# A change to a kernel

A Trainium2 kernel in raw Bass. Each change is traced through the code before it is run; then its result is given, and at the end why.

## The inputs

From the reference program:

~~~python
D_MODEL = 1024
BATCH = 1
SEQ = 256
DEPTH = 2
ROPE_THETA = 10000.0
NORM_EPS = 1e-6
QBLK = 128
NEG = -1e30
A_HEADS = 6
A_HEAD_DIM = 64
A_CONFIGS = ((128, 1), (512, 4), (2048, 16))
B_HEADS = 6
B_NOPE = 64
B_ROPE = 32
B_V = 64
B_Q_LORA = 384
B_KV_LORA = 128
C_HEADS = 4
C_QK = 32
C_V = 2 * C_QK
C_SUBLN_EPS = 1e-5
A_WIDTH = A_HEADS * A_HEAD_DIM
B_WIDTH = B_HEADS * B_V
C_WIDTH = C_HEADS * C_V
MIX_WIDTH = A_WIDTH + B_WIDTH + C_WIDTH
IN_SPLITS = (A_WIDTH, A_WIDTH, A_WIDTH,
             B_Q_LORA, B_KV_LORA, B_ROPE,
             C_HEADS * 2 * C_QK, C_HEADS * 2 * C_QK, C_WIDTH)
IN_COLS = int(sum(IN_SPLITS))
D_FF = 4 * D_MODEL
DEPTH_2 = 4
N_MIXERS = 3
N_RET = len(range(0, DEPTH_2, N_MIXERS))
N_CF = len(range(1, DEPTH_2, N_MIXERS))
N_SC = len(range(2, DEPTH_2, N_MIXERS))
RET_HEADS = 4
RET_DK = D_MODEL // RET_HEADS
RET_VDIM = 2 * D_MODEL
RET_DV = RET_VDIM // RET_HEADS
RET_CHUNK = 128
RET_IN = 2 * D_MODEL + 2 * RET_VDIM
ROPE_BASE = 10000.0
def setup_inputs(seed=0):
    out = dict(first_inputs(seed))
    for name, value in second_inputs(seed + 1).items():
        if name != "x":
            out[name + "_2"] = value
    return out
def setup_inputs(seed=0):
    import zlib
    import numpy as np
    out = dict(_drawn_inputs(seed))
    spreads = {}
    factors = {'mla_q_norm_g': 7.759,
     'mla_kv_norm_g': 3.167,
     'cf_b_pw1_2': 6.71,
     'cf_b_dw_2': 3.241,
     'cf_ln_b_2': 7.594,
     'cf_b_pw2_2': 4.181}
    for name, (base, spread) in spreads.items():
        noise = np.random.default_rng([zlib.crc32(name.encode()), seed]).standard_normal(out[name].shape)
        drawn = base * np.exp(spread * noise) if base else spread * noise
        out[name] = jnp.asarray(drawn.astype(out[name].dtype))
    for name, factor in factors.items():
        out[name] = (out[name] * factor).astype(out[name].dtype)
    return out
~~~

## The kernel

This version passes the check below. Parts that the changes do not touch are left out, as marked.

~~~python
from contextlib import ExitStack
import math
import concourse.bass as bass
from concourse import mybir
F32 = mybir.dt.float32
F32R = mybir.dt.float32r
I32 = mybir.dt.int32
ALU = mybir.AluOpType
ACT = mybir.ActivationFunctionType
AX = mybir.AxisListType
P = 128
D = 1024
S = 256
NT = S // P
KC = D // P
FF = 4 * D
DEPTH1, DEPTH2 = 2, 4
AH, AD = 6, 64
BH, BN, BR, BV = 6, 64, 32, 64
BQ, BKV = 384, 128
CH, CQ, CV = 4, 32, 64
# ... lines 22 to 35 left out
RING = 4
Z_LEN, TAP_SETS = 284, 8
Z_ACT = ((0, 0), (1, 0), (2, 1), (3, 1), (0, 2), (1, 3))
AHEAD = 3
TW = 2048
# ... lines 41 to 67 left out
ALL = "attn mlp1 mlpf mlp2 ret cf sc"
# ... lines 69 to 73 left out
        self.index = index
        self.tile0 = sum(TILES[k] for k, _ in SECTIONS[:index])
        self.tiles = TILES[self.kind]
    def slot(self, c):
        return (self.tile0 + c) % RING
# ... lines 79 to 82 left out
        self.sem = sem
        self.base = [sum(incs.get(k, 0) for k, _ in SECTIONS[:i]) for i in range(len(SECTIONS) + 1)]
    def at(self, sec, n):
        v = n + self.base[sec.index]
        return max(v, 0) if isinstance(v, int) else v
class Chain:
    def __init__(self, eng, sem):
        self.eng, self.sem, self.n = eng, sem, 0
# ... lines 91 to 97 left out
def build(nc, a, out):
    ctx = ExitStack()
    with ctx:
        def sb(name, shape, dt=F32):
            return ctx.enter_context(nc.sbuf_tensor(name, shape, dt))
        def sem(name):
            return ctx.enter_context(nc.semaphore(name))
        w_raw = sb("w_raw", [P, RING, TW])
        w_hi = sb("w_hi", [P, RING, TW], F32R)
        w_lo = sb("w_lo", [P, RING, TW], F32R)
        x = sb("x_res", [P, NT, D])
        xT = sb("xT", [P, KC, 2, S], F32R)
        xT_h, xT_l = xT[:, :, 0, :], xT[:, :, 1, :]
# ... lines 111 to 115 left out
        ident = sb("ident", [P, P])
        rope = sb("rope", [P, NT, 96])
        masks = sb("masks", [P, 2, 384])
# ... lines 119 to 121 left out
        lam_rows = sb("lam_rows", [P, DEPTH1, 4 * CQ])
        sub_g = sb("sub_g", [P, DEPTH1, CV])
        st = sb("st", [P, 120])
        pos_i = sb("pos_i", [P, NT], I32)
        z_even = sb("z_even", [P, 4, 2, Z_LEN])
        first_g = sb("first_g", [P, KC])
        ps = ctx.enter_context(nc.psum_tensor("ps", [P, 8, 512], F32))
# ... lines 129 to 137 left out
        tmp, tmp2 = region(15360, 1024), region(0, 1024)
        rows = region(11072, 1024)
        s_ang, s_n, s_r, s_inv = region(8000, NT, 128), region(8256, NT, 128), region(8512, NT, 128), region(8768, 128)
# ... lines 141 to 195 left out
        mhalf = sb("mhalf", [P, 8])
        raw_in = [sem(f"raw_in{i}") for i in range(RING)]
        hi_ready = [sem(f"hi_ready{i}") for i in range(RING)]
        lo_ready = [sem(f"lo_ready{i}") for i in range(RING)]
        used = [sem(f"used{i}") for i in range(RING)]
# ... lines 201 to 208 left out
        xT_ready = Stage(sem("xT_ready"), times(8, ALL))
        xT_hi = Stage(sem("xT_hi"), times(16, ALL))
# ... lines 211 to 273 left out
        conv_e = Stage(sem("conv_e"), {"cf": KC})
        conv_a = Stage(sem("conv_a"), {"cf": KC})
        conv_T = Stage(sem("conv_T"), {"cf": 3})
        silu_done = Stage(sem("silu_done"), {"cf": 4})
        bias_in = Stage(sem("bias_in"), {"cf": 16})
        hh_ready = Stage(sem("hh_ready"), {"cf": 4})
# ... lines 280 to 286 stand in the diff
        angle_ready, sin_ready, lam_sum, lam_exp = sem("angle_ready"), sem("sin_ready"), sem("lam_sum"), sem("lam_exp")
        halves_ready = sem("halves_ready")
        vec_step, pool_step, act_step = sem("vec_step"), sem("pool_step"), sem("act_step")
        stored = sem("stored")
        sections = [Section(i) for i in range(len(SECTIONS))]
        pairs = [(sections[i - 1] if i else None, sec) for i, sec in enumerate(sections)]
# ... lines 293 to 299 stand in the diff
        def norm_gain(sec, c):
            return first_g[:, c:c + 1] if sec.index == 0 else gain(*norm_of(sec), c)
        def before_cf(sec):
            return sec.index + 1 < len(sections) and sections[sec.index + 1].kind == "cf"
# ... lines 304 to 356 left out
        def row_load(name, src, n=D):
# ... lines 358 to 360 left out
        row_loads = [row_load("ln1", a["ln1_g"]), row_load("ln2", a["ln2_g"]),
# ... lines 362 to 366 left out
        def tiles_of(sec):
# ... lines 368 to 403 left out
            elif sec.kind == "sc":
                w = a["sc_w_in_2"][0].rearrange("(c p) n -> p c n", p=P)
                outs = list(down_tiles(a["sc_w_out_2"][0], D))
                for n in range(16):
                    if n in SC_OUT:
                        yield outs[SC_OUT.index(n)]
# ... lines 410 to 418 left out
        def _(sp):
            def load(sec, c, view):
                slot = sec.slot(c)
                sp.wait_ge(lo_ready[slot], sec.fill(c))
# ... lines 423 to 433 stand in the diff
                sp.dma_start(out[0, t * P:(t + 1) * P, :], x[:, t, :]).then_inc(stored, 16)
            sp.wait_ge(stored, 16 * NT)
        @block.tensor
        def _(pe):
            def tile_ready(sec, c):
                slot = sec.slot(c)
                pe.wait_ge(lo_ready[slot], sec.fill(c) + 1)
                return slot
            def three(dst, lh, ll, rh, rl, start, stop):
                pe.matmul(dst, lh, rh, start=start, stop=False)
                pe.matmul(dst, lh, rl, start=False, stop=False)
                return pe.matmul(dst, ll, rh, start=False, stop=stop)
            def keep_busy(bank, n):
                for _ in range(n):
# ... lines 448 to 454 stand in the diff
                        keep_busy(*((7, 2) if t == 0 else (1, 4)))
                    if sec.kind in ("cf", "sc"):
                        pe.wait_ge(xn_ready.sem, xn_ready.at(sec, t + 1))
# ... lines 458 to 464 stand in the diff
                return sec.kind in ("cf", "sc") or (prev is not None and prev.kind == "mlpf")
            def wide_part(sec, c, t, kc, n, wsl, bank, off, start, stop):
                slot = sec.slot(c)
# ... lines 468 to 474 stand in the diff
                        for kl in range(4):
                            if t == 0 and h == 1 and kl == 2 and prev is not None and not slow_feed(prev, sec):
                                feed_x(prev, sec, 1)
                            ins = wide_part(sec, h, t, 4 * h + kl, 512, slice(kl * 512, (kl + 1) * 512), t, 0,
                                            h == 0 and kl == 0, h == 1 and kl == 3)
                        if t == 1:
                            ins.then_inc(used[sec.slot(h)], 1)
                    if t == 0 and slow_feed(prev, sec):
                        feed_x(prev, sec, 1)
            def first_ups(prev, sec):
                for t in range(NT):
                    for j in range(2):
                        tile_ready(sec, j)
# ... lines 488 to 492 left out
                        if t == 1:
                            ins.then_inc(used[sec.slot(j)], 1)
# ... lines 495 to 506 left out
            def wide(sec, c, n, h, bank0):
# ... lines 508 to 514 left out
                ins.then_inc(used[slot], 1)
            def up(sec, bank, c, between=None):
# ... lines 517 to 524 left out
                ins.then_inc(used[slot], 1)
            def up_halves(sec, k, c, between=None):
# ... lines 527 to 539 left out
                ins.then_inc(used[slot], 1)
# ... lines 541 to 548 left out
            def down(sec, k, c, first=False):
# ... lines 550 to 555 left out
                ins.then_inc(used[slot], 1)
            def last_downs(sec, k, c, then, late=False):
# ... lines 558 to 561 left out
                for i, t, h in parts:
# ... lines 563 to 568 left out
                    if t == 1 and h == 1:
                        ins.then_inc(used[slot], 1)
# ... lines 571 to 594 left out
            def attn(prev, sec, then):
                first_group(prev, sec)
                def turn_rows():
                    pe.wait_ge(rows_in, 16 * len(row_loads))
# ... lines 599 to 802 left out
            def ret(prev, sec, then):
# ... lines 804 to 840 left out
                for h in range(RH):
                    for kt in range(2):
                        for c in range(2):
                            cq, ck = 2 * h + c, 8 + 2 * h + c
                            dst = ps[:, 4 + h, 0:S] if kt == 0 else ps[:, 4 + h, S:S + P]
# ... lines 846 to 876 left out
                ins.then_inc(used[slot], 1)
# ... lines 878 to 883 left out
            def cf(prev, sec, then):
# ... lines 885 to 923 left out
                pe.wait_ge(conv_a.sem, conv_a.at(sec, KC))
# ... lines 925 to 939 left out
            def sc(prev, sec, then):
# ... lines 941 to 955 left out
                down(sec, 0, SC_OUT[0], first=True)
                ups(2)
                ups(3)
# ... lines 959 to 967 stand in the diff
                        after = sections[sec.index + 1]
                        if done == slow_feed(sec, after):
                            feed_x(sec, after, 0)
                dict(attn=attn, mlp1=mlp, mlpf=mlp, mlp2=mlp, ret=ret, cf=cf, sc=sc)[sec.kind](prev, sec, then)
        @block.scalar
        def _(act):
            def prepare(sec, c):
                if sec.tile0 + c + AHEAD >= N_TILES:
                    return
                slot, fill = sec.slot(c + AHEAD), sec.fill(c + AHEAD)
# ... lines 978 to 983 stand in the diff
                slot, fill, part = sec.slot(c + AHEAD), sec.fill(c + AHEAD), slice(i * TW // 2, (i + 1) * TW // 2)
                if i == 0:
                    act.wait_ge(raw_in[slot], fill * 16 + 16)
                    act.wait_ge(used[slot], fill)
                    act.activation(w_hi[:, slot, part], w_raw[:, slot, part], ACT.Copy)
                else:
                    act.activation(w_hi[:, slot, part], w_raw[:, slot, part], ACT.Copy).then_inc(hi_ready[slot], 1)
            def load_row(sec):
                i = sec.layer
                src = (a["final_g"].rearrange("(a n) -> a n", a=1) if sec.kind == "mlpf"
                       else a["norm_g_2"][i, 3:4] if sec.kind == "mlp2" else a["norm_g_2"][i, 1:2])
                act.dma_start(row[:], src.to_broadcast([P, D])).then_inc(row_in.sem, 16)
            def sum_added(prev, t):
                if prev.kind in POST.split():
                    for h in range(2):
                        b = 2 * t + h
                        act.wait_ge(post_sq.sem, post_sq.at(prev, b - 1))
                        if prev.kind == "cf":
                            act.wait_ge(hh_ready.sem, hh_ready.at(prev, b + 1))
                            src = chh[:, t, h * 512:(h + 1) * 512]
                        elif b < 3:
                            act.wait_ge(acc_ready.sem, acc_ready.at(prev, b + 1))
                            src = ps[:, b, :]
                        else:
                            act.wait_ge(used[prev.slot(prev.tiles - 1)], prev.fill(prev.tiles - 1) + 1)
                            src = ps[:, b, :]
                        scale = r2[:, t:t + 1] if prev.kind == "mlp2" else 1.0
                        act.activation(two(junk)[:, h, :], src, ACT.Square, scale=scale, accum_out=pss[:, b:b + 1]).then_inc(post_sq.sem, 1)
# ... lines 1012 to 1014 left out
            def sum_x(prev, sec, t):
                if prev is not None:
                    act.wait_ge(x_half.sem, x_half.at(prev, 2 * t + 2))
                act.wait_ge(ss_ready.sem, ss_ready.at(sec, t))
                act.activation(junk, x[:, t, :], ACT.Square, accum_out=ss[:, t:t + 1]).then_inc(ss_ready.sem, 1)
            def feed_x(sec, t):
# ... lines 1021 to 1027 stand in the diff
                    if t == 1 and sec is not None and sec.kind in ("cf", "sc"):
                        act.wait_ge(ss_ready.sem, ss_ready.at(sec, 1))
                    if prev is not None:
                        sum_added(prev, t)
                    if sec is None:
                        continue
# ... lines 1034 to 1039 stand in the diff
                    prepare(sec, -1)
# ... lines 1041 to 1049 stand in the diff
                if sec.kind not in ("attn", "mlp1"):
                    if prev is not None:
                        act.wait_ge(x_half.sem, x_half.at(prev, 4))
                    load_row(sec)
            def mlp(prev, sec):
                begin(prev, sec)
                for t in range(NT):
                    if t == 0:
                        act.wait_ge(wu_ready.sem, wu_ready.at(sec, 1))
                    else:
                        act.wait_ge(used[sec.slot(1)], sec.fill(1) + 1)
                    act.activation(relu[:, t, :], ps[:, t, :], ACT.Relu).then_inc(relu_done.sem, 1)
                    prepare(sec, t)
                for k in range(2):
                    act.wait_ge(uT_ready.sem, uT_ready.at(sec, k + 1))
                    act.activation(u_h[:, k, :, :].rearrange("p a b -> p (a b)"), ps[:, 4 + k, :], ACT.Copy).then_inc(feed_hi.sem, 1)
# ... lines 1066 to 1068 left out
                for k in range(2, STEPS):
                    act.wait_ge(used[sec.slot(2 * k - 2)], sec.fill(2 * k - 2) + 1)
                    act.wait_ge(sum_done.sem, sum_done.at(sec, k - 3))
                    act.activation(two(ulow[:, k % 2, :]), ps[:, up_bank(k):up_bank(k) + 2, S:2 * S], ACT.Copy).then_inc(low_sb.sem, 1)
                    prepare(sec, 2 * k - 1)
                    act.wait_ge(used[sec.slot(2 * k - 1)], sec.fill(2 * k - 1) + 1)
                    act.wait_ge(sq_done.sem, sq_done.at(sec, k + 1))
                    act.activation(u_h[:, k % 2, :, :].rearrange("p a b -> p (a b)"), sq[:, k % 2, :], ACT.Copy).then_inc(feed_hi.sem, 1)
                    prepare(sec, 2 * k)
            def evac(sec, g, n=512):
                tile = 2 * g + 3 if sec.kind == "attn" and g >= 3 else 2 * g + 1
                act.wait_ge(used[sec.slot(tile)], sec.fill(tile) + 1)
# ... lines 1081 to 1084 left out
                elif g < 8:
                    dst = rqk[:, 0, 512 * g:512 * g + 512] if g < 4 else rv[:, 0, 512 * (g - 4):512 * (g - 3)]
# ... lines 1087 to 1097 left out
            def attn(prev, sec):
# ... lines 1099 to 1116 left out
                for c in range(4):
                    act.wait_ge(lat_T.sem, lat_T.at(sec, c // 2 + 1))
                    act.activation(u_h[:, c // 2, c % 2, :], ps[:, 4 + c // 2, (c % 2) * S:(c % 2 + 1) * S], ACT.Copy,
                                   scale=gain("qn" if c < 3 else "kvn", sec.layer, c % 3)).then_inc(lat_hi.sem, 1)
# ... lines 1121 to 1124 left out
                for t in range(NT):
                    if t == 0:
                        act.wait_ge(uq_ready.sem, uq_ready.at(sec, 1))
                    else:
                        act.wait_ge(used[sec.slot(UQ)], sec.fill(UQ) + 1)
# ... lines 1130 to 1134 left out
                def block_out(m):
# ... lines 1136 to 1140 left out
                    act.activation(qkT[0:d, b % 2, :], ps[0:d, 4, :], ACT.Copy).then_inc(qkT_sb.sem, 1)
                for s in range(STAGES):
# ... lines 1143 to 1146 left out
                    if s == LATE - 1:
                        act.wait_ge(feed_T.sem, feed_T.at(sec, 1))
                        act.activation(u_h[:, 0, :, :].rearrange("p a b -> p (a b)"), ps[:, 4, :], ACT.Copy).then_inc(feed_hi.sem, 1)
                    m = map_at(s - 3)
                    if ends_set(m) and set_of(m) % 2:
# ... lines 1152 to 1155 left out
                        act.activation(pT[:, e % 3, :], ps[:, 6, 0:384], ACT.Copy).then_inc(pT_a.sem, 1)
# ... lines 1157 to 1166 left out
                    if m is not None and m >= C_MAPS and m % 2:
                        i = pv_of(set_of(m))
                        act.wait_ge(pv_ready.sem, pv_ready.at(sec, i + 1))
                        if i == CH + 5:
                            act.wait_ge(used[sec.slot(OUT_TILE)], sec.fill(OUT_TILE) + 1)
                        act.activation(pair_out(i)[0], ps[:, 7, 0:S], ACT.Copy).then_inc(feed_hi.sem, 1)
# ... lines 1173 to 1183 left out
            def ret(prev, sec):
# ... lines 1185 to 1199 left out
                for b in range(0, 8, 2):
# ... lines 1201 to 1203 left out
                    act.activation(rqkT[:, 2 * b:2 * b + 2, :].rearrange("p a b -> p (a b)"), ps[:, 4 + b % 4, :],
                                   ACT.Copy).then_inc(qk_a.sem, 1)
# ... lines 1206 to 1218 left out
                def high(k):
                    act.wait_ge(feed_T.sem, feed_T.at(sec, k + 1))
                    if k >= 2:
                        act.wait_ge(used[sec.slot(24 + k - 2)], sec.fill(24 + k - 2) + 1)
# ... lines 1223 to 1237 left out
            def cf(prev, sec):
                def conv_out(c):
                    act.wait_ge(conv_e.sem, conv_e.at(sec, c + 1))
                    act.activation(ccv[:, c, :], ps[:, c % 4, 0:S], ACT.Identity, bias=gain("bdw", 0, c)).then_inc(conv_a.sem, 1)
                begin(prev, sec)
                for t in range(NT):
                    if t == 0:
                        act.wait_ge(wu_ready.sem, wu_ready.at(sec, 1))
                    else:
                        act.wait_ge(used[sec.slot(1)], sec.fill(1) + 1)
                    act.activation(cwide[:, t, :], ps[:, t, :], ACT.Copy).then_inc(wu_sb.sem, 1)
                for j in range(4):
# ... lines 1250 to 1254 left out
                    else:
                        act.wait_ge(used[sec.slot(2 * j + 1)], sec.fill(2 * j + 1) + 1)
# ... lines 1257 to 1274 left out
                act.dma_start(cbias, a["cf_b_pw2_2"].to_broadcast([P, D])).then_inc(bias_in.sem, 16)
# ... lines 1276 to 1279 left out
                for k in range(4):
# ... lines 1281 to 1288 left out
                    if k >= 2:
                        act.wait_ge(used[sec.slot(8 + k - 2)], sec.fill(8 + k - 2) + 1)
                    act.activation(u_h[:, k % 2, :, :], csl[:, k % 2, :, :], ACT.Copy).then_inc(feed_hi.sem, 1)
                    if k >= 2:
                        prepare(sec, 7 + k)
            def sc(prev, sec):
                def high(k):
                    act.wait_ge(y_ready.sem, y_ready.at(sec, k + 1))
                    if k >= 2:
                        act.wait_ge(used[sec.slot(SC_OUT[k - 2])], sec.fill(SC_OUT[k - 2]) + 1)
                    act.activation(u_h[:, k % 2, :, :], sy[:, k % 2, :, :], ACT.Copy).then_inc(feed_hi.sem, 1)
                begin(prev, sec)
                for t in range(NT):
                    if t == 0:
                        act.wait_ge(wu_ready.sem, wu_ready.at(sec, 1))
                    else:
                        act.wait_ge(used[sec.slot(1)], sec.fill(1) + 1)
                    act.activation(swide[:, t, :], ps[:, t, :], ACT.Copy).then_inc(wu_sb.sem, 1)
                for n in range(15):
# ... lines 1308 to 1313 left out
                    if q < 2:
                        if n < 2:
                            act.wait_ge(uT_ready.sem, uT_ready.at(sec, n + 1))
                        else:
                            act.wait_ge(used[sec.slot(n)], sec.fill(n) + 1)
                        act.wait_ge(y_ready.sem, y_ready.at(sec, j - 1))
                        act.wait_ge(z_done.sem, z_done.at(sec, j - 1))
                        dst = (sgb, sgc)[q]
                        act.activation(dst[:, j % 2, :, :].rearrange("p a b -> p (a b)"), ps[:, 4 + (3 * j + q) % 4, :],
                                       ACT.Copy).then_inc(gates_sb.sem, 1)
                    if q == 0 and j > 0:
                        high(j - 1)
# ... lines 1326 to 1344 stand in the diff
        def rotate(eng, step, v, h, half, cos, sin, ra, rb):
            shape = [P, h, 2, half]
            v4 = v.rearrange("p h (a d) -> p h a d", a=2)
            ra4 = ra.rearrange("p (h a d) -> p h a d", h=h, a=2)
            rb4 = rb.rearrange("p (h a d) -> p h a d", h=h, a=2)
            eng.tensor_tensor(ra4, v4, cos.unsqueeze(1).unsqueeze(1).to_broadcast(shape), ALU.mult)
            step.link(eng.tensor_tensor(rb4, v4, sin.unsqueeze(1).unsqueeze(1).to_broadcast(shape), ALU.mult))
            eng.tensor_tensor(v4[:, :, 0, :], ra4[:, :, 0, :], rb4[:, :, 1, :], ALU.subtract)
            return eng.tensor_tensor(v4[:, :, 1, :], rb4[:, :, 0, :], ra4[:, :, 1, :], ALU.add)
        @block.gpsimd
        def _(pool):
            step = Chain(pool, pool_step)
            def rsqrt(dst, mid, src, n, scale, eps):
                step.link(pool.tensor_scalar(mid, src, scale, eps, ALU.mult, ALU.add))
                return pool.tensor_tensor(dst, mid, mhalf[:, 0:n], ALU.pow)
            def begin(prev, sec):
                for t in range(NT):
                    if prev is not None and prev.kind in POST.split():
                        pool.wait_ge(post_sum.sem, post_sum.at(prev, t + 1))
                        pool.tensor_tensor(prs[:, t:t + 1], pms[:, t:t + 1], mhalf[:, 0:1], ALU.pow).then_inc(post_rs.sem, 1)
# ... lines 1365 to 1392 left out
            def attn(sec):
# ... lines 1394 to 1396 left out
                pool.tensor_tensor(lrs, lms, mhalf[:, 0:4], ALU.pow).then_inc(lat_rs.sem, 1)
# ... lines 1398 to 1416 left out
                rsqrt(srs, sms, sss, 8, 1.0 / CV, SUB_EPS).then_inc(sub_rs.sem, 1)
# ... lines 1418 to 1426 left out
            step.link(pool.memset(mhalf[:], -0.5))
# ... lines 1428 to 1432 left out
        def _(vec):
            step = Chain(vec, vec_step)
            tt, ts, stt = vec.tensor_tensor, vec.tensor_scalar, vec.scalar_tensor_tensor
            def prepare(sec, c):
                if sec.tile0 + c + AHEAD < N_TILES:
# ... lines 1438 to 1443 stand in the diff
                    if i == 0:
                        vec.wait_ge(hi_ready[slot], sec.fill(c + AHEAD) + 1)
                        tt(w_lo[:, slot, part], w_raw[:, slot, part], w_hi[:, slot, part].bitcast(F32), ALU.subtract)
                    else:
                        tt(w_lo[:, slot, part], w_raw[:, slot, part], w_hi[:, slot, part].bitcast(F32), ALU.subtract).then_inc(lo_ready[slot], 1)
# ... lines 1449 to 1452 left out
            def add(prev, t):
                if t == 0 and prev.kind in POST.split() + ["mlpf"]:
                    vec.wait_ge(row_in.sem, row_in.at(prev, 16))
                part = (tmp, tmp2)[t]
                if prev.kind in ("mlp2", "ret", "sc"):
                    vec.wait_ge(post_sq.sem, post_sq.at(prev, 2 * t + 1))
                for h in range(2):
# ... lines 1460 to 1464 left out
                    else:
                        vec.wait_ge(used[prev.slot(prev.tiles - 1)], prev.fill(prev.tiles - 1) + 1)
                    if prev.kind == "attn":
                        tt(x[:, t, c], ps[:, b, :], x[:, t, c], ALU.add).then_inc(x_half.sem, 1)
                    elif prev.kind == "mlp1":
                        stt(x[:, t, c], ps[:, b, :], r2[:, t:t + 1], x[:, t, c], ALU.mult, ALU.add).then_inc(x_half.sem, 1)
                    elif prev.kind == "mlpf":
                        stt(x[:, t, c], ps[:, b, :], r2[:, t:t + 1], x[:, t, c], ALU.mult, ALU.add).then_inc(xf_half.sem, 1)
                    elif prev.kind == "cf":
                        tt(chh[:, t, c], ps[:, b, :], cbias[:, c], ALU.add).then_inc(hh_ready.sem, 1)
# ... lines 1475 to 1481 left out
                if prev.kind in POST.split():
# ... lines 1483 to 1486 left out
                    for h in range(2):
                        c = slice(h * 512, (h + 1) * 512)
                        stt(x[:, t, c], part[:, c], prs[:, t:t + 1], x[:, t, c], ALU.mult, ALU.add).then_inc(x_half.sem, 1)
                if prev.kind == "mlpf":
                    vec.wait_ge(xf_half.sem, xf_half.at(prev, 2 * t + 2))
                    vec.wait_ge(fin_rs.sem, fin_rs.at(prev, t + 1))
                    for h in range(2):
                        c = slice(h * 512, (h + 1) * 512)
                        stt(x[:, t, c], x[:, t, c], frs[:, t:t + 1], row[:, c], ALU.mult, ALU.mult).then_inc(x_half.sem, 1)
            def feed_x(sec, t):
# ... lines 1497 to 1503 stand in the diff
                    if prev is not None:
                        add(prev, t)
                    if sec is None:
                        continue
                    if sec.kind in ("cf", "sc"):
                        vec.wait_ge(x_half.sem, x_half.at(prev, 2 * t + 2))
# ... lines 1510 to 1515 stand in the diff
                def low(k):
                    vec.wait_ge(feed_hi.sem, feed_hi.at(sec, k + 1))
                    src = ps[:, 4 + k, :] if k < 2 else sq[:, k % 2, :]
                    tt(u_l[:, k % 2, :, :].rearrange("p a b -> p (a b)"), src,
                       u_h[:, k % 2, :, :].rearrange("p a b -> p (a b)").bitcast(F32), ALU.subtract).then_inc(feed_lo.sem, 1)
                begin(prev, sec)
                for t in range(NT):
                    vec.wait_ge(relu_done.sem, relu_done.at(sec, t + 1))
                    stt(usq[:, t, :], ps[:, t, :], 0.0, relu[:, t, :], ALU.max, ALU.mult).then_inc(sq_done.sem, 1)
# ... lines 1525 to 1540 left out
                for k in range(2, STEPS):
                    vec.wait_ge(low_sb.sem, low_sb.at(sec, k - 1))
                    tt(two(uadd[:, k % 2, :]), ps[:, up_bank(k):up_bank(k) + 2, 0:S], two(ulow[:, k % 2, :]), ALU.add).then_inc(sum_done.sem, 1)
                    vec.wait_ge(sum_done.sem, sum_done.at(sec, k - 1))
                    vec.wait_ge(feed_lo.sem, feed_lo.at(sec, k - 1))
                    stt(sq[:, k % 2, :], uadd[:, k % 2, :], 0.0, uadd[:, k % 2, :], ALU.max, ALU.mult).then_inc(sq_done.sem, 1)
# ... lines 1547 to 1557 left out
            def angles():
                vec.wait_ge(pos_in, 16)
                vec.wait_ge(inv_in, 16)
# ... lines 1561 to 1567 left out
                src = s_ang
                for part in TWO_PI_PARTS:
                    step.link(stt(s_r, s_n, -part, src, ALU.mult, ALU.add))
                    src = s_r
                ts(s_r, s_r, -PI_BELOW, PI_BELOW, ALU.max, ALU.min).then_inc(angle_ready, 1)
                vec.wait_ge(lam_in, 32)
# ... lines 1574 to 1579 left out
            def finish_setup():
# ... lines 1581 to 1585 left out
                step.link(tt(neglam, le[:, :, 1], le[:, :, 0], ALU.subtract))
                for l in range(DEPTH1):
                    lam_init = 0.8 - 0.6 * math.exp(-0.3 * l)
                    ts(neglam[:, l:l + 1], neglam[:, l:l + 1], lam_init, None, ALU.subtract)
                    ins = ts(sub_g[:, l, :], sub_g[:, l, :], 1.0 - lam_init, None, ALU.mult)
                step.link(ins)
            def attn(prev, sec):
                c64, s64 = [rope[:, t, 0:32] for t in range(NT)], [rope[:, t, 32:64] for t in range(NT)]
                c32, s32 = [rope[:, t, 64:80] for t in range(NT)], [rope[:, t, 80:96] for t in range(NT)]
                def evac(p, n=512):
                    tile = 2 * p + 3 if p >= 3 else 2 * p + 1
                    vec.wait_ge(used[sec.slot(tile)], sec.fill(tile) + 1)
                    c = 512 * GROUPS[p]
# ... lines 1599 to 1605 stand in the diff
                vec.wait_ge(rstd_ready.sem, rstd_ready.at(sec, 2))
                evac(0)
                prepare(sec, 1)
                prepare(sec, 2)
                if sec.index == 0:
                    columns()
                prepare(sec, 3)
                if sec.index == 0:
                    angles()
                evac(1)
                if sec.index == 0:
# ... lines 1617 to 1619 left out
                vec.wait_ge(rope_in, 16)
# ... lines 1621 to 1625 left out
                for c in range(4):
                    vec.wait_ge(lat_hi.sem, lat_hi.at(sec, c // 2 * 2 + 2))
                    stt(u_l[:, c // 2, c % 2, :], ps[:, 4 + c // 2, (c % 2) * S:(c % 2 + 1) * S],
                        gain("qn" if c < 3 else "kvn", sec.layer, c % 3), u_h[:, c // 2, c % 2, :].bitcast(F32),
                        ALU.mult, ALU.subtract).then_inc(lat_lo.sem, 1)
# ... lines 1631 to 1643 left out
                for t in range(NT):
                    if t == 0:
                        vec.wait_ge(ukv_ready.sem, ukv_ready.at(sec, 1))
                    else:
                        vec.wait_ge(used[sec.slot(UKV)], sec.fill(UKV) + 1)
# ... lines 1649 to 1653 left out
                vec.wait_ge(masks_in, 16)
# ... lines 1655 to 1679 left out
                for s in range(STAGES):
# ... lines 1681 to 1683 left out
                    if s == LATE - 1:
                        vec.wait_ge(feed_hi.sem, feed_hi.at(sec, C_FED))
                        tt(u_l[:, 0, :, :].rearrange("p a b -> p (a b)"), ps[:, 4, :],
                           u_h[:, 0, :, :].rearrange("p a b -> p (a b)").bitcast(F32), ALU.subtract).then_inc(feed_lo.sem, 1)
# ... lines 1688 to 1703 left out
                    elif m is not None and m >= C_MAPS and m % 2:
# ... lines 1705 to 1707 left out
                        tt(lo, ps[:, 7, 0:S], hi.bitcast(F32), ALU.subtract).then_inc(feed_lo.sem, 1)
                    if s == 12:
# ... lines 1710 to 1712 left out
                        vec.tensor_reduce(sss, tmp[:, 0:512].rearrange("p (h d) -> p h d", d=CV), AX.X, ALU.add).then_inc(sub_ss.sem, 1)
# ... lines 1714 to 1741 left out
            def ret(prev, sec):
                def evac(g):
                    vec.wait_ge(used[sec.slot(2 * g + 1)], sec.fill(2 * g + 1) + 1)
                    dst = rqk[:, 1, 512 * g:512 * g + 512] if g < 4 else rv[:, 1, 512 * (g - 4):512 * (g - 3)]
# ... lines 1746 to 1792 left out
                for h in range(RH):
                    vec.wait_ge(ret_scores.sem, ret_scores.at(sec, h + 1))
                    tt(rST[:, h, :], ps[:, 4 + h, 0:384], rD[:, h, :], ALU.mult).then_inc(ret_decayed.sem, 1)
# ... lines 1796 to 1825 left out
            def cf(prev, sec):
# ... lines 1827 to 1831 left out
                def glu(j):
# ... lines 1833 to 1835 left out
                    else:
                        vec.wait_ge(used[sec.slot(2 * j)], sec.fill(2 * j) + 1)
# ... lines 1838 to 1866 left out
                for t in range(NT):
                    vec.wait_ge(gn_rs.sem, gn_rs.at(sec, t + 1))
                    stt(gshift[:, t:t + 1], mv[:, t:t + 1, 0], -1.0, grs[:, t:t + 1], ALU.mult, ALU.mult).then_inc(gn_shift.sem, 1)
                for k in range(4):
                    vec.wait_ge(feed_hi.sem, feed_hi.at(sec, k + 1))
                    tt(u_l[:, k % 2, :, :], csl[:, k % 2, :, :], u_h[:, k % 2, :, :].bitcast(F32), ALU.subtract).then_inc(feed_lo.sem, 1)
# ... lines 1873 to 1875 left out
            def sc(prev, sec):
                def low(k):
                    vec.wait_ge(feed_hi.sem, feed_hi.at(sec, k + 1))
                    tt(u_l[:, k % 2, :, :], sy[:, k % 2, :, :], u_h[:, k % 2, :, :].bitcast(F32), ALU.subtract).then_inc(feed_lo.sem, 1)
# ... lines 1880 to 1884 left out
                for j in range(4):
# ... lines 1886 to 1889 left out
                    vec.wait_ge(used[sec.slot(h)], sec.fill(h) + 1)
# ... lines 1891 to 1895 left out
                    for k in range(SCK):
                        for f in range(2):
                            c = 2 * j + f
                            src = sz[:, j % 2, f, k:k + S]
                            if k == 0:
                                ins = ts(scv[:, f, :], src, gain("wconv", k, c), None, ALU.mult)
                            else:
                                ins = stt(scv[:, f, :], src, gain("wconv", k, c), scv[:, f, :], ALU.mult, ALU.add)
                        step.link(ins)
                    vec.wait_ge(feed_lo.sem, feed_lo.at(sec, j - 1))
                    tt(sy[:, j % 2, :, :], scv[:, :, :], sgb[:, j % 2, :, :], ALU.mult).then_inc(y_ready.sem, 1)
                    prepare(sec, h)
                    if j == 1:
                        prepare(sec, 6)
                    if j == 3:
# ... lines 1911 to 1917 stand in the diff
CONSTANTS = ("c_ident", "c_rope", "c_masks", "c_invfreq", "c_decay")
NAMES = ("x", "w_in", "ln1_g", "mla_q_norm_g", "mla_w_uq", "mla_kv_norm_g", "mla_w_ukv", "diff_lambda", "diff_subln_g",
         "w_o", "ln2_g", "w_up", "w_down", "final_g", "positions_2", "norm_g_2", "ret_w_in_2", "ret_gn_g_2",
         "ret_w_out_2", "cf_w_pw1_2", "cf_b_pw1_2", "cf_w_dw_2", "cf_b_dw_2", "cf_ln_g_2", "cf_ln_b_2", "cf_w_pw2_2",
         "cf_b_pw2_2", "sc_w_in_2", "sc_w_conv_2", "sc_w_out_2", "mlp_w1_2", "mlp_w2_2")
def constants():
# ... lines 1924 to 1931 left out
    rope = np.concatenate([*tables(AD), *tables(CQ)], axis=1).reshape(NT, P, 96).transpose(1, 0, 2)
# ... lines 1933 to 1937 left out
    masks = np.stack([np.concatenate([m[:P, :P], m[P:, :]], axis=1) for m in (dil, cau)], axis=1)
# ... lines 1939 to 1959 left out
~~~

## The check

Each version is built for the chip and then run in the instruction-level simulator with its race detector on. The run must end, and the outputs must be finite and agree with the reference within bounds. A version can fail by a data race, a semaphore race, a deadlock, NaN or inf, wrong values, a read of memory that it has not written, or a refusal by the build. The simulator fills memory that was never written with NaN and refuses most reads of bytes that still belong to an earlier tile.

## Change 1, to the kernel above

~~~diff
--- before.py
+++ after.py
@@ -280,7 +280,8 @@
         gates_sb = Stage(sem("gates_sb"), {"sc": 8})
         z_done = Stage(sem("z_done"), {"sc": 4})
         y_ready = Stage(sem("y_ready"), {"sc": 4})
-        first_g_in = sem("first_g_in")
+        first_g_in, first_T, first_ready = sem("first_g_in"), sem("first_T"), sem("first_ready")
+        first_hi, first_lo = sem("first_hi"), sem("first_lo")
         x_in, ident_in, rope_in, masks_in = [sem(f"x_in{t}") for t in range(NT)], sem("ident_in"), sem("rope_in"), sem("masks_in")
         rows_in, pos_in, lam_in, inv_in = sem("rows_in"), sem("pos_in"), sem("lam_in"), sem("inv_in")
         rowsT, gains_ready = sem("rowsT"), sem("gains_ready")
@@ -293,7 +294,9 @@
         def gain(name, index, c):
             r = ROWS[name] + index
             return gcol[:, c, r:r + 1]
-        def xT_bank(c, t):
+        def xT_bank(sec, c, t):
+            if sec.index == 0 and t == 1:
+                return ps[:, 2 + c // 4, c % 4 * P:(c % 4 + 1) * P]
             return ps[:, 4 + c // 2, c % 2 * S + t * P:c % 2 * S + (t + 1) * P]
         def up_bank(k):
             return 6 - 2 * (k % 2)
@@ -423,11 +426,22 @@
                 n = view.shape[1] * view.shape[2]
                 dst = w_raw[:, slot, 0:n].rearrange("p (c n) -> p c n", c=view.shape[1])
                 sp.dma_start(dst, view).then_inc(raw_in[slot], 16)
-            for t in range(NT):
-                sp.dma_start(x[:, t, :], a["x"][0, t * P:(t + 1) * P, :]).then_inc(x_in[t], 16)
+            def load_constants():
+                for dst, src, s in (*row_loads,
+                                    (pos_i[:], a["positions_2"][0].rearrange("(t p) -> p t", p=P), pos_in),
+                                    (s_inv, a["c_invfreq"].to_broadcast([P, 128]), inv_in),
+                                    (lam_rows[:].rearrange("p l n -> p (l n)"), a["diff_lambda"].rearrange("(o l) a b -> o (l a b)", o=1).to_broadcast([P, DEPTH1 * 4 * CQ]), lam_in),
+                                    (sub_g[:].rearrange("p l n -> p (l n)"), a["diff_subln_g"].rearrange("(o l) n -> o (l n)", o=1).to_broadcast([P, DEPTH1 * CV]), lam_in),
+                                    (rope[:], a["c_rope"], rope_in), (masks[:], a["c_masks"], masks_in)):
+                    with nc.allow_non_contiguous_dma(reason="256 positions"):
+                        sp.dma_start(dst, src).then_inc(s, 16)
             for sec in sections:
                 for c, view in enumerate(tiles_of(sec)):
+                    if sec.index == 0 and c < NT:
+                        sp.dma_start(x[:, c, :], a["x"][0, c * P:(c + 1) * P, :]).then_inc(x_in[c], 16)
                     load(sec, c, view)
+                    if sec.index == 0 and c == AHEAD:
+                        load_constants()
             last = sections[-1]
             for t in range(NT):
                 sp.wait_ge(x_half.sem, x_half.at(last, 2 * t + 2))
@@ -448,7 +462,7 @@
                     pe.matmul(ps[:, bank, 0:S], ident[:], masks[:, 0, 0:S], start=True, stop=True)
             def feed_x(prev, sec, t):
                 src = xn if sec.kind in ("cf", "sc") else x
-                if t == 1:
+                if t == 1 and sec.index > 0:
                     pe.wait_ge(xT_lo.sem, xT_lo.at(sec, KC))
                 for h in range(2):
                     if sec.kind in ("cf", "sc") and h == 0:
@@ -458,7 +472,7 @@
                     elif prev is not None:
                         pe.wait_ge(x_half.sem, x_half.at(prev, 2 * t + h + 1))
                     for c in range(4 * h, 4 * h + 4):
-                        ins = pe.transpose(xT_bank(c, t), src[:, t, c * P:(c + 1) * P], ident[:])
+                        ins = pe.transpose(xT_bank(sec, c, t), src[:, t, c * P:(c + 1) * P], ident[:])
                         if c % 2:
                             ins.then_inc(xT_ready.sem, 1)
             def slow_feed(prev, sec):
@@ -468,7 +482,21 @@
                 pe.wait_ge(xT_lo.sem, xT_lo.at(sec, 8 * t + kc + 1))
                 return three(ps[:, bank, off:off + n], xT_h[:, kc, t * P:(t + 1) * P], xT_l[:, kc, t * P:(t + 1) * P],
                              w_hi[:, slot, wsl], w_lo[:, slot, wsl], start, stop)
+            def very_first_group(sec):
+                for h in range(2):
+                    for t in range(NT):
+                        for kl in range(4):
+                            if h == 0 and kl == 0:
+                                pe.wait_ge(first_lo, 1)
+                            elif h == 1 or kl == 2:
+                                tile_ready(sec, h)
+                            ins = wide_part(sec, h, t, 4 * h + kl, 512, slice(kl * 512, (kl + 1) * 512), t, 0,
+                                            h == 0 and kl == 0, h == 1 and kl == 3)
+                    ins.then_inc(used[sec.slot(h)], 1)
             def first_group(prev, sec):
+                if sec.index == 0:
+                    very_first_group(sec)
+                    return
                 for t in range(NT):
                     for h in range(2):
                         tile_ready(sec, h)
@@ -959,9 +987,13 @@
                 down(sec, 1, SC_OUT[1])
                 last_downs(sec, 2, SC_OUT[2], then, True)
             pe.wait_ge(ident_in, 16)
+            pe.wait_ge(first_g_in, 16)
+            pe.transpose(ps[:, 0, 0:KC], tmp[0:KC, 0:P], ident[0:KC, 0:KC]).then_inc(first_T, 1)
             for t in range(NT):
                 pe.wait_ge(x_in[t], 16)
                 feed_x(None, sections[0], t)
+            for _ in range(5):
+                pe.matmul(ps[:, 1, 0:P], ident[:], ident[:], start=True, stop=True)
             for prev, sec in pairs:
                 def then(done):
                     if sec.index + 1 < len(sections):
@@ -978,6 +1010,10 @@
                 act.wait_ge(raw_in[slot], fill * 16 + 16)
                 act.wait_ge(used[slot], fill)
                 act.activation(w_hi[:, slot, :], w_raw[:, slot, :], ACT.Copy).then_inc(hi_ready[slot], 1)
+            def prepare_first():
+                act.wait_ge(raw_in[0], 16)
+                act.activation(w_hi[:, 0, 0:TW // 2], w_raw[:, 0, 0:TW // 2], ACT.Copy).then_inc(first_hi, 1)
+                act.activation(w_hi[:, 0, TW // 2:TW], w_raw[:, 0, TW // 2:TW], ACT.Copy).then_inc(hi_ready[0], 1)
             def prepare_half(sec, c, i):
                 if sec.tile0 + c + AHEAD >= N_TILES:
                     return
@@ -1021,7 +1057,7 @@
                 for c in range(KC):
                     if c % 2 == 0:
                         act.wait_ge(xT_ready.sem, xT_ready.at(sec, 4 * t + c // 2 + 1))
-                    act.activation(xT_h[:, c, t * P:(t + 1) * P], xT_bank(c, t), ACT.Copy,
+                    act.activation(xT_h[:, c, t * P:(t + 1) * P], xT_bank(sec, c, t), ACT.Copy,
                                    scale=norm_gain(sec, c)).then_inc(xT_hi.sem, 1)
             def begin(prev, sec):
                 for t in range(NT):
@@ -1034,6 +1070,8 @@
                     if sec.kind in ("cf", "sc"):
                         sum_x(prev, sec, t)
                     feed_x(sec, t)
+                    if prev is None and t == 0:
+                        prepare_first()
                 if sec is None:
                     return
                 if prev is not None:
@@ -1041,9 +1079,8 @@
                     if sec.kind not in MLP.split():
                         prepare(sec, 0)
                 else:
-                    for c in range(-AHEAD, 1):
+                    for c in range(1 - AHEAD, 1):
                         prepare(sec, c)
-                    load_constants()
                 if sec.kind in ("attn", "ret"):
                     for t in range(NT):
                         sum_x(prev, sec, t)
@@ -1326,19 +1363,11 @@
                     if n == SC_UP[3] + 2:
                         prepare(sec, SC_OUT[1])
                         high(3)
-            def load_constants():
-                for dst, src, s in (*row_loads,
-                                    (pos_i[:], a["positions_2"][0].rearrange("(t p) -> p t", p=P), pos_in),
-                                    (s_inv, a["c_invfreq"].to_broadcast([P, 128]), inv_in),
-                                    (lam_rows[:].rearrange("p l n -> p (l n)"), a["diff_lambda"].rearrange("(o l) a b -> o (l a b)", o=1).to_broadcast([P, DEPTH1 * 4 * CQ]), lam_in),
-                                    (sub_g[:].rearrange("p l n -> p (l n)"), a["diff_subln_g"].rearrange("(o l) n -> o (l n)", o=1).to_broadcast([P, DEPTH1 * CV]), lam_in),
-                                    (rope[:], a["c_rope"], rope_in), (masks[:], a["c_masks"], masks_in)):
-                    with nc.allow_non_contiguous_dma(reason="256 positions"):
-                        act.dma_start(dst, src).then_inc(s, 16)
             act.dma_start(ident[:], a["c_ident"]).then_inc(ident_in, 16)
-            with nc.allow_non_contiguous_dma(reason="one gain per input column"):
-                act.dma_start(first_g[:], a["ln1_g"][0].rearrange("(c p) -> p c", p=P)).then_inc(first_g_in, 16)
-            act.wait_ge(first_g_in, 16)
+            act.dma_start(tmp[0:KC, 0:P], a["ln1_g"][0].rearrange("(c p) -> c p", p=P)).then_inc(first_g_in, 16)
+            act.wait_ge(pool_step, 1)
+            act.activation(st[:, 9:10], mhalf[:, 0:1], ACT.Copy)
+            act.wait_ge(first_ready, 1)
             for prev, sec in pairs:
                 dict(attn=attn, mlp1=mlp, mlpf=mlp, mlp2=mlp, ret=ret, cf=cf, sc=sc)[sec.kind](prev, sec)
             begin(sections[-1], None)
@@ -1438,6 +1467,11 @@
                     slot = sec.slot(c + AHEAD)
                     vec.wait_ge(hi_ready[slot], sec.fill(c + AHEAD) + 1)
                     tt(w_lo[:, slot, :], w_raw[:, slot, :], w_hi[:, slot, :].bitcast(F32), ALU.subtract).then_inc(lo_ready[slot], 1)
+            def prepare_first():
+                vec.wait_ge(first_hi, 1)
+                tt(w_lo[:, 0, 0:TW // 2], w_raw[:, 0, 0:TW // 2], w_hi[:, 0, 0:TW // 2].bitcast(F32), ALU.subtract).then_inc(first_lo, 1)
+                vec.wait_ge(hi_ready[0], 1)
+                tt(w_lo[:, 0, TW // 2:TW], w_raw[:, 0, TW // 2:TW], w_hi[:, 0, TW // 2:TW].bitcast(F32), ALU.subtract).then_inc(lo_ready[0], 1)
             def prepare_half(sec, c, i):
                 if sec.tile0 + c + AHEAD < N_TILES:
                     slot, part = sec.slot(c + AHEAD), slice(i * TW // 2, (i + 1) * TW // 2)
@@ -1497,7 +1531,7 @@
                 for c in range(KC):
                     if c % 2 == 0:
                         vec.wait_ge(xT_hi.sem, xT_hi.at(sec, 8 * t + c + 2))
-                    stt(xT_l[:, c, t * P:(t + 1) * P], xT_bank(c, t), norm_gain(sec, c),
+                    stt(xT_l[:, c, t * P:(t + 1) * P], xT_bank(sec, c, t), norm_gain(sec, c),
                         xT_h[:, c, t * P:(t + 1) * P].bitcast(F32), ALU.mult, ALU.subtract).then_inc(xT_lo.sem, 1)
             def begin(prev, sec):
                 for t in range(NT):
@@ -1510,6 +1544,8 @@
                         vec.wait_ge(rstd_ready.sem, rstd_ready.at(sec, t + 1))
                         ts(xn[:, t, :], x[:, t, :], rstd[:, t:t + 1], None, ALU.mult).then_inc(xn_ready.sem, 1)
                     feed_x(sec, t)
+                    if prev is None and t == 0:
+                        prepare_first()
                 if sec is not None and prev is not None:
                     prepare(sec, -1)
             def mlp(prev, sec):
@@ -1599,7 +1635,7 @@
                     ts(pr[:, 1, c:c + n], ps[:, 2 * (p % 2) + 1, 0:n], rstd[:, 1:2], None, ALU.mult).then_inc(evac_v.sem, 1)
                 begin(prev, sec)
                 if sec.index == 0:
-                    for c in range(-AHEAD, 1):
+                    for c in range(1 - AHEAD, 1):
                         prepare(sec, c)
                 else:
                     prepare(sec, 0)
@@ -1911,7 +1947,9 @@
                         prepare(sec, 13)
                     low(j)
                 prepare(sec, 14)
-            vec.wait_ge(first_g_in, 16)
+            vec.wait_ge(first_T, 1)
+            vec.tensor_copy(first_g[:], ps[:, 0, 0:KC]).then_inc(first_ready, 1)
+            vec.wait_ge(first_ready, 1)
             for prev, sec in pairs:
                 dict(attn=attn, mlp1=mlp, mlpf=mlp, mlp2=mlp, ret=ret, cf=cf, sc=sc)[sec.kind](prev, sec)
             begin(sections[-1], None)
~~~

### Trace

1. Hunks in order.
 - Five semaphores: `first_T`, `first_ready`, `first_hi`, `first_lo` are new beside `first_g_in`.
 - `xT_bank` takes `sec`; section 0, t=1 moves from banks 4-7 to banks 2-3, four 128-column blocks per bank.
 - SP now issues x between weight tiles and the constants after tile 3.
 - PE `feed_x` drops the `xT_lo` wait at t=1 in section 0.
 - `very_first_group` runs h outside t on banks 0 and 1.
 - PE transposes the gain rows from `tmp` into bank 0, and adds five warm-up matmuls on bank 1.
 - ACT and DVE get `prepare_first` (ring slot 0 in halves); their prepare loops start at `1 - AHEAD`.
 - ACT loses `load_constants`, loads gains into `tmp[0:KC, 0:P]`, and does a small activation into `st[:, 9:10]`.
 - DVE copies bank 0 into `first_g`.

2. Gains. The DMA fills `tmp[0:8, 0:128]` and raises `first_g_in` to 16. PE waits for that and for `ident_in`, then transposes [8,128] into `ps[:, 0, 0:8]`, [128,8], with an 8x8 identity. DVE waits `first_T` 1, copies to SBUF and raises `first_ready`. ACT and DVE both wait on it before `norm_gain` reads `first_g`. A PSUM read by VectorE is legal. Is bank 0 overwritten too early? Its next writer is the first matmul of `very_first_group`, which waits `first_lo` and `xT_lo` 1, both raised by DVE after its own `first_ready` wait. Ordered.

3. The warm activation. `act.wait_ge(pool_step, 1)` is met by `step.link(pool.memset(mhalf[:], -0.5))`, the only printed set-up link, so `mhalf` is written before ACT reads it. Who else owns column 9 of `st` is in left-out lines.

4. SP order. The first trips are x0, tile 0, x1, tile 1, tile 2, tile 3, then the constants. Each of the first four loads waits `lo_ready[slot] >= 0`. Tile 4 waits `lo_ready[0] >= 1`, which DVE `prepare_first` raises. Could this close a cycle? ACT `prepare_first` needs only `raw_in[0]` 16, and DVE needs `first_hi` then `hi_ready[0]`; neither needs tile 4 or a constant. No cycle. The constants' destinations `s_inv` (from 8768) and `rows` (11072 to 12096) do not meet `tmp` at 15360.

5. Slot 0 halves. TW/2 = 1024 columns, which is kl 0 and 1 of 512 each. ACT converts columns 0:1024 and raises `first_hi`; DVE subtracts and raises `first_lo`. The second halves use `hi_ready[0]` and `lo_ready[0]`, one increment each, the same totals as the removed `prepare(sec, -3)`. Remaining prepares run c=-2,-1,0 for slots 1, 2, 3. Counts balance.

6. `very_first_group`. At h=0, t=0, kl=0 it waits `first_lo`; at kl=2 it waits `tile_ready` of slot 0. At h=1 it waits slot 1. Bank 0 starts at (h0,t0,kl0) and bank 1 at (h0,t1,kl0); each stops at h=1, kl=3. The two open groups lie in different banks, so neither `first_mm` clears the other's bits. `used` is raised once per h after t=1, and `evac` waits on tile 1, after both banks finish. The warm-up writes on bank 1 precede that bank's start in PE order. The last `xT_lo` wait is 8+7+1 = 16, so later PE writes to banks 2-7 come after every feed read. This closes reuse.

7. Dropping the t=1 wait. PE writes banks 2-3 while ACT and DVE may still read t=0 in banks 4-7. Different banks, so the dropped wait is harmless for t=0.

8. Within t=1, though, `ps[:, 2 + c // 4, c % 4 * P:...]` puts c=0..3 in bank 2 and c=4..7 in bank 3. PE raises `xT_ready` at odd c: after c=1 the value is 5. ACT's wait at c=0 is 4*1+0+1 = 5, so ACT may read bank 2, columns 0:256, while PE transposes c=2 and 3 into bank 2, columns 256:512. Does any line keep PE out until ACT has left, or ACT out until c=3 is written? PE's only t=1 wait is `x_in[1]`, and ACT waits only for the pair. Nothing orders them.

9. The same for the readers. DVE at t=1, c=0 waits `xT_hi` 8+0+2 = 10, meaning ACT has finished c=0 and 1. ACT goes straight to c=2 in the same bank 2, needing only `xT_ready` 6. So DVE reading c=0 and ACT reading c=2 share bank 2 on all quadrants with no semaphore between them. At c=4 and 6 this repeats in bank 3.

10. Did the old layout have this? Old blocks used bank `4 + c // 2`: one pair per bank. PE raised `xT_ready` only after both blocks of the bank were written, and DVE's wait covered both ACT reads of that bank. The old t=1 wait on `xT_lo` kept PE away until t=0 reads were over. The pairwise counts therefore gave bank-level order, and two pairs per bank break it.

11. Does disjointness of columns excuse it? The Trainium skill's PSUM page says that two engines on one bank and quadrant at once raise `PSUM_COLLISION`, disjoint columns and read-read pairs included, and asks for semaphores by bank and quadrant, not by address.

12. Could `prepare_first` separate them in time? ACT waits `raw_in[0]` and makes two copies before t=1, which likely lets PE finish first. DVE also does two 1024-column subtracts before t=1, which delay it. These make an overlap less likely but are no order: x1 may land late, since it is issued after tile 0, and ACT can then be waiting exactly at `xT_ready` 5.

13. Weighing. Gains, ring counts, accumulation and progress hold up. The one fault found is unordered access to banks 2 and 3 in section 0, t=1: PE write against ACT read first, then ACT read against DVE read. Values would be right by address, so the forecast is a report of a PSUM bank conflict. The doubt is whether the detector judges by bank order or only by addresses and actual overlap.

Verdict before the run: it fails with a data race (chance of passing: 42 in 100).

### Result

The version failed with a data race.

~~~text
PsumBankConflict: PSUM bank conflict (core 0): Activation READ(ps) and the earlier PE WRITE(ps) both use PSUM bank 2, partitions 0-31, and nothing orders them: the earlier instruction is PE instruction #13 and engine Activation is only synchronized with PE instructions through #11.
Prior Instruction I-727 :  PE Matmult out=[dt.float32@ps_set+1408:[[4096, 128], [1, 128]]] in=[dt.float32@ident_set:[[128, 128], [1, 128]], dt.float32@x_res_set+1408:[[2048, 128], [1, 128]]] start_tensor_calc=True stop_tensor_calc=True is_transpose=True tile_size=(128, 128) tile_position=(0, 0)  update:S[xT_ready]++1
Current Instruction I-12342 : ACT Activation wait:S[xT_ready]>=5 out=[dt.float32r@xT_set+128:[[4096, 128], [1, 128]]] in=[dt.float32@ps_set+1024:[[4096, 128], [1, 128]], 0, dt.float32@first_g_set:[[8, 128], [1, 1]], 0] func=ActivationFunctionType.Copy  update:S[xT_hi]++1
~~~

## Trying a fix

Step 8 found it: PE #13 writes c=3 at `ps_set+1408`, ACT reads c=0 at `+1024`, both bank 2, and `xT_ready>=5` covers PE only through #11, c=1. Step 9 is the DVE twin. Both waits must cover four blocks, keeping banks 2-3.

~~~diff
--- before.py
+++ after.py
@@ -1057,5 +1057,6 @@
                 for c in range(KC):
                     if c % 2 == 0:
-                        act.wait_ge(xT_ready.sem, xT_ready.at(sec, 4 * t + c // 2 + 1))
+                        more = 1 if sec.index == 0 and t == 1 and c % 4 == 0 else 0
+                        act.wait_ge(xT_ready.sem, xT_ready.at(sec, 4 * t + c // 2 + 1 + more))
                     act.activation(xT_h[:, c, t * P:(t + 1) * P], xT_bank(sec, c, t), ACT.Copy,
                                    scale=norm_gain(sec, c)).then_inc(xT_hi.sem, 1)
@@ -1531,5 +1532,6 @@
                 for c in range(KC):
                     if c % 2 == 0:
-                        vec.wait_ge(xT_hi.sem, xT_hi.at(sec, 8 * t + c + 2))
+                        more = 2 if sec.index == 0 and t == 1 and c % 4 == 0 else 0
+                        vec.wait_ge(xT_hi.sem, xT_hi.at(sec, 8 * t + c + 2 + more))
                     stt(xT_l[:, c, t * P:(t + 1) * P], xT_bank(sec, c, t), norm_gain(sec, c),
                         xT_h[:, c, t * P:(t + 1) * P].bitcast(F32), ALU.mult, ALU.subtract).then_inc(xT_lo.sem, 1)
~~~

ACT now waits for 6 and 8 before banks 2 and 3, and DVE for 12 and 16, so each bank passes whole from PE to ACT to DVE. PE raises 8 and ACT raises 16 without needing the later reader, so no cycle forms. The risk left is a second fault hidden by the first, such as the owner of `st[:, 9:10]` or of `tmp` in left-out lines. Chance of passing: 83 in 100.

The patched version passed the check.

The run confirms that waits of 6 and 8 on ACT, and 12 and 16 on DVE, satisfy the check; the patched version was not run on a chip. The patch cures the fault: each bank now passes whole from PE to ACT to DVE. It gives up the overlap of these engines within one bank, and keeps the rest of the change. No run tested the DVE line alone, so its need is not proven by a run.

## Why change 1 failed

The deciding rule is the Trainium skill's PSUM page, and the message applies it: two engines must be ordered by bank and quadrant, even at disjoint columns. On a chip an actual overlap raises `PSUM_COLLISION` and mostly corrupts the read. Whether these timings overlap there is not run.

Before the change each pair had its own bank (`4 + c // 2`), so a count per pair was also a count per bank.

The trace in hindsight. The forecast before the first run was right, and step 8 decided it. Step 3 leans on left-out set-up lines for the first `pool_step` increment, and step 4 on the left-out `fill`.

The second fault, in step 9 (DVE and ACT reading one bank), follows from the printed counts but is not named by the message. It stood in the failing version and is closed in the patched version.

The result settles step 13's doubt: the checker goes by bank and missing order, though the columns differ.

To carry over. When a change packs more blocks into one PSUM bank, recount every semaphore between its writer and readers per bank and quadrant, between readers on two engines too: a count that covers only the columns being read no longer keeps the engines apart.
